# A change to a kernel

A Trainium2 kernel in raw Bass. Each change is traced through the code before it is run; then its result is given, and at the end why.

## The inputs

From the reference program:

~~~python
D_MODEL = 1024
BATCH = 1
SEQ = 256
DEPTH = 2
CHUNK = 64
EPS = 1e-6
HG_HEADS = 4
HG_DK = 128
HG_DV = 128
HG_WIDTH = HG_HEADS * HG_DV
SW_HEADS = 8
KV_HEADS = 2
GROUP = SW_HEADS // KV_HEADS
HEAD_DIM = 64
SW_WIDTH = SW_HEADS * HEAD_DIM
KV_WIDTH = KV_HEADS * HEAD_DIM
WINDOW = 128
W_CHUNKS = WINDOW // CHUNK
IN_WIDTH = 4 * HG_WIDTH + SW_WIDTH + 2 * KV_WIDTH + 2 * D_MODEL
D_FF = 3584
N_EXPERTS = 8
TOP_K = 2
N_DENSE = (DEPTH + 1) // 2
N_MOE = DEPTH // 2
PLE_DIM = 256
kernel_name = "hybrid_hgrn2_swa_moe_trunk"
_drawn_inputs = setup_inputs
def setup_inputs(seed: int = 0) -> dict:
    key = jax.random.key(seed)
    ks = jax.random.split(key, 24)
    f32 = jnp.float32
    def nrm(k, shape, fan_in):
        return jax.random.normal(k, shape, f32) * fan_in ** -0.5
    def gain(k, shape):
        return 1.0 + 0.02 * jax.random.normal(k, shape, f32)
    return {
        "x": jax.random.normal(ks[0], (BATCH, SEQ, D_MODEL), f32),
        "p": jax.random.normal(ks[1], (DEPTH, BATCH, SEQ, PLE_DIM), f32),
        "lb_logits": jax.random.normal(ks[2], (DEPTH, HG_WIDTH), f32),
        "g_mix": gain(ks[3], (DEPTH, D_MODEL)),
        "w_in": nrm(ks[4], (DEPTH, D_MODEL, IN_WIDTH), D_MODEL),
        "q_norm": gain(ks[5], (DEPTH, HEAD_DIM)),
        "k_norm": gain(ks[6], (DEPTH, HEAD_DIM)),
        "sinks": 0.5 * jax.random.normal(ks[7], (DEPTH, SW_HEADS), f32),
        "hgrn_norm": gain(ks[8], (DEPTH, HG_WIDTH)),
        "w_pa": nrm(ks[9], (DEPTH, HG_WIDTH, D_MODEL), HG_WIDTH),
        "w_pb": nrm(ks[10], (DEPTH, SW_WIDTH, D_MODEL), SW_WIDTH),
        "w_o": nrm(ks[11], (DEPTH, D_MODEL, D_MODEL), D_MODEL),
        "g_ffn": gain(ks[12], (DEPTH, D_MODEL)),
        "w_dense_gate": nrm(ks[13], (N_DENSE, D_MODEL, D_FF), D_MODEL),
        "w_dense_up": nrm(ks[14], (N_DENSE, D_MODEL, D_FF), D_MODEL),
        "w_dense_down": nrm(ks[15], (N_DENSE, D_FF, D_MODEL), D_FF),
        "w_router": nrm(ks[16], (N_MOE, D_MODEL, N_EXPERTS), D_MODEL),
        "w_moe_gate": nrm(ks[17], (N_MOE, N_EXPERTS, D_MODEL, D_FF), D_MODEL),
        "w_moe_up": nrm(ks[18], (N_MOE, N_EXPERTS, D_MODEL, D_FF), D_MODEL),
        "w_moe_down": nrm(ks[19], (N_MOE, N_EXPERTS, D_FF, D_MODEL), D_FF),
        "g_ple": gain(ks[20], (DEPTH, D_MODEL)),
        "w_ple_gate": nrm(ks[21], (DEPTH, D_MODEL, D_MODEL), D_MODEL),
        "w_ple_up": nrm(ks[22], (DEPTH, PLE_DIM, D_MODEL), PLE_DIM),
    }
def setup_inputs(seed=0):
    import zlib
    import numpy as np
    out = dict(_drawn_inputs(seed))
    spreads = {}
    factors = {'q_norm': 6.389, 'k_norm': 3.697, 'sinks': 8.0, 'g_ple': 8.0}
    for name, (base, spread) in spreads.items():
        noise = np.random.default_rng([zlib.crc32(name.encode()), seed]).standard_normal(out[name].shape)
        drawn = base * np.exp(spread * noise) if base else spread * noise
        out[name] = __import__('jax').numpy.asarray(drawn.astype(out[name].dtype))
    for name, factor in factors.items():
        out[name] = (out[name] * factor).astype(out[name].dtype)
    return out
~~~

## The kernel

This version passes the check below. Parts that the changes do not touch are left out, as marked.

~~~python
from contextlib import ExitStack
import concourse.bass as bass
from concourse import mybir
ALU = mybir.AluOpType
ACT = mybir.ActivationFunctionType
F32 = mybir.dt.float32
F32R = mybir.dt.float32r
I32 = mybir.dt.int32
U8 = mybir.dt.uint8
AX_X = mybir.AxisListType.X
P = 128
BANK = 512
EPS = 1e-6
CHUNK = 64
HEADS = 4
SW_HEADS = 8
KV_HEADS = 2
HEAD_DIM = 64
TOP_K = 2
RAW_SLOTS = 6
SLOTS = 3
UNIT = 2048
MASKED = -1e30
F_LEAST = 1e-19
def build_trunk(nc, x_in, p_in, lb_logits, g_mix, w_in, q_norm, k_norm, sinks, hgrn_norm, w_pa, w_pb, w_o,
                g_ffn, w_dense_gate, w_dense_up, w_dense_down, w_router, w_moe_gate, w_moe_up, w_moe_down,
                g_ple, w_ple_gate, w_ple_up, out):
    _, SEQ, D = x_in.shape
    DEPTH = p_in.shape[0]
# ... lines 30 to 33 left out
    TILES = SEQ // P
    KD = D // P
    HW = HEADS * P
    SW = SW_HEADS * HEAD_DIM
    KV = KV_HEADS * HEAD_DIM
    STEPS = D_FF // BANK
    EXTRA = 3
    ITEMS = EXPERTS + EXTRA + 1
    assert DEPTH == 2 and TILES == 2 and D == 1024 and HW == BANK and SW == BANK and D_FF % BANK == 0
    assert PLE == 2 * P and TOP_K * SEQ < (EXTRA + 1) * (P + 1) and KV * 2 == 256
# ... lines 44 to 46 left out
    F, Q, G, QA, KVA, I, GATES = range(7)
    IN_COLUMNS = [(HW, BANK), (0, BANK), (3 * HW, BANK), (4 * HW, BANK), (4 * HW + SW, 2 * KV), (2 * HW, BANK)]
    COLUMN_BANK = [4, 2, 0, 2, 0, 2, 0, 0, 0, 0]
    IN_COLUMNS += [(4 * HW + SW + 2 * KV + c * BANK, BANK) for c in range(2 * D // BANK)]
    OUTS = len(IN_COLUMNS) * TILES
    PER_STEP = 2 * KD * BANK // UNIT + BANK // P * D // UNIT
    G_UNITS = KD * BANK // UNIT
    D_UNITS = BANK // P * D // UNIT
    PER_ITEM = STEPS * PER_STEP
    assert PER_ITEM % SLOTS == 0 and PER_ITEM % RAW_SLOTS == 0
    def in_units(layer):
        units = []
        for c0, width in IN_COLUMNS:
            per = UNIT // width
            for k0 in range(0, KD, per):
                units.append(rows(w_in[layer], k0, per)[:, :, c0:c0 + width])
        return units
    def wide_units(w):
        return [rows(w, k0, UNIT // D) for k0 in range(0, w.shape[0] // P, UNIT // D)]
    MIX_UNITS = [in_units(i) + wide_units(w_pa[i]) + wide_units(w_pb[i]) + wide_units(w_o[i]) for i in range(DEPTH)]
    PLE_UNITS = [wide_units(w_ple_gate[i]) + wide_units(w_ple_up[i]) for i in range(DEPTH)]
    IN_UNITS = len(in_units(0))
    COLUMN_UNIT = [sum(KD * width // UNIT for _, width in IN_COLUMNS[:c]) for c in range(len(IN_COLUMNS) + 1)]
    GATE_UNITS = D * D // P // UNIT
    PA_AT, PB_AT = IN_UNITS, IN_UNITS + 2
    WO_AT = IN_UNITS + 4
    def column_units(w, step):
        return [rows(w, k0, UNIT // BANK)[:, :, step * BANK:(step + 1) * BANK]
                for k0 in range(0, KD, UNIT // BANK)]
    def down_units(w, step):
        kt = BANK // P
        return [rows(w, step * kt + k0, UNIT // D) for k0 in range(0, kt, UNIT // D)]
# ... lines 79 to 83 left out
                units += down_units(down, s - 1)
        return units + down_units(down, STEPS - 1)
    DENSE_UNITS = mixer_units(w_dense_gate[0], w_dense_up[0], w_dense_down[0])
    MIX0 = 0
    DENSE0 = len(MIX_UNITS[0])
    PLE0 = DENSE0 + len(DENSE_UNITS)
    MIX1 = PLE0 + len(PLE_UNITS[0])
    UP1 = MIX1 + len(MIX_UNITS[1])
    MOE = UP1 + 1
    MIX_AT = [MIX0, MIX1]
# ... lines 94 to 99 stand in the diff
    OUT_BANK = [2, 2, 6]
    NORM_BANK = [0, 0, 4]
    def item_gate(s):
        return 0 if s == 0 else 2 * G_UNITS + (s - 1) * PER_STEP
    def item_up(s):
        return item_gate(s) + G_UNITS
    def item_down(s):
        return item_up(s + 1) + G_UNITS if s + 1 < STEPS else PER_ITEM - D_UNITS
    with ExitStack() as ctx:
        def sb(name, shape, dt=F32):
            return ctx.enter_context(nc.sbuf_tensor(name, shape, dt))
        def sem(name):
            return ctx.enter_context(nc.semaphore(name))
        raw = sb("raw", [P, RAW_SLOTS, UNIT])
        w_hi = sb("w_hi", [P, SLOTS, UNIT], F32R)
        w_lo = sb("w_lo", [P, SLOTS, UNIT], F32R)
        x = sb("x", [P, TILES, D])
        normed = sb("normed", [P, TILES, D])
        hT = [sb("hT_hi", [P, KD, SEQ], F32R), sb("hT_lo", [P, KD, SEQ], F32R)]
        inner = [sb("inner_hi", [P, 4 * SEQ], F32R), sb("inner_lo", [P, 4 * SEQ], F32R)]
# ... lines 120 to 125 left out
        act = [wide[:, n * BANK:(n + 1) * BANK] for n in range(2)]
# ... lines 127 to 136 left out
        att = normed.rearrange("p t n -> p (t n)")
# ... lines 138 to 143 left out
        qbT = qk_mem[:, 0:1024].rearrange("p (h t) -> p h t", h=HEADS)
# ... lines 145 to 149 left out
        ident = sb("ident", [P, P])
# ... lines 151 to 158 left out
        before = sb("before", [P, EXPERTS, EXPERTS])
        param_rows = sb("param_rows", [P, P])
        params = sb("params", [P, P])
        lb = sb("lb", [P, DEPTH, HEADS])
        lb_rest = sb("lb_rest", [P, DEPTH, HEADS])
        lb_tmp = sb("lb_tmp", [P, 6, HEADS])
        sink_row = sb("sink_row", [P, DEPTH, SW_HEADS])
        router_parts = sb("router_parts", [P, KD, 2, EXPERTS], F32R)
        router = deep[:, 0:KD * EXPERTS].rearrange("p (k e) -> p k e", k=KD)
        scratch = [score_mem[:, n * P:(n + 1) * P] for n in range(2)]
        minus_half = sb("minus_half", [P, 32])
        sumsq = sb("sumsq", [P, TILES])
# ... lines 171 to 189 left out
        over = sb("over", [P, EXPERTS])
        over_before = sb("over_before", [P, EXPERTS])
        extra_of = sb("extra_of", [P, EXTRA, EXPERTS])
        item_place = sb("item_place", [P, TILES, ITEMS])
        item_gate_w = sb("item_gate_w", [P, TILES, ITEMS])
        item_expert = sb("item_expert", [P, ITEMS])
        item_expert_i = sb("item_expert_i", [P, ITEMS], I32)
        n_items = sb("n_items", [P, 1])
        n_items_i = sb("n_items_i", [P, 1], I32)
        ps = ctx.enter_context(nc.psum_tensor("ps", [P, 8, BANK], F32))
# ... lines 200 to 209 stand in the diff
        pool_constants = sem("pool_constants")
        vector_constants = sem("vector_constants")
        params_transposed = sem("params_transposed")
        params_ready = sem("params_ready")
        lb_exps = sem("lb_exps")
        lb_diffs = sem("lb_diffs")
        vector_step = sem("vector_step")
        pool_step = sem("pool_step")
        squares_ready = sem("squares_ready")
        rstd_ready = sem("rstd_ready")
        normed_ready = sem("normed_ready")
        x_transposed = sem("x_transposed")
# ... lines 222 to 226 left out
        hT_high = sem("hT_high")
        hT_ready = sem("hT_ready")
# ... lines 229 to 299 left out
        ple_up_taken = sem("ple_up_taken")
        stored = sem("stored")
        MIX_GAIN, FFN_GAIN, PLE_GAIN = 0, DEPTH * KD, 2 * DEPTH * KD
        HGRN_GAIN = 3 * DEPTH * KD
        LB_AT = HGRN_GAIN + DEPTH * HEADS
        Q_GAIN = LB_AT + DEPTH * HEADS
        K_GAIN = Q_GAIN + DEPTH
        PARAM_ROWS = K_GAIN + DEPTH
        PARAM_DMAS = 3 + 2 + 4
        block = ctx.enter_context(nc.Block())
# ... lines 310 to 333 stand in the diff
            def load_p(layer):
                sp.dma_start(p_tok[:, :, :], p_in[layer, 0].rearrange("(t p) d -> p t d", p=P)).then_inc(p_loaded, 16)
            load_p(0)
            for n, source in list(enumerate(MIX_UNITS[0] + DENSE_UNITS + PLE_UNITS[0]))[2:]:
                load_unit(n, source)
            sp.wait_ge(p_transposed, 1)
            load_p(1)
            for n, source in enumerate(MIX_UNITS[1] + PLE_UNITS[1][GATE_UNITS:]):
                load_unit(MIX1 + n, source)
            for n, source in enumerate(mixer_units(w_moe_gate[0, 0], w_moe_up[0, 0], w_moe_down[0, 0])):
                load_unit(MOE + n, source)
            sp.wait_ge(routed, 1)
            count = sp.value_load(n_items_i[0:1, 0:1], min_val=EXPERTS, max_val=EXPERTS + EXTRA)
            with sp.Fori(1, count) as t:
                e = sp.value_load(item_expert_i[0:1, bass.ds(t, 1)], min_val=0, max_val=EXPERTS - 1)
                def expert(w):
                    return w[0, bass.ds(e, 1), :, :].rearrange("e k n -> (e k) n")
                for n, source in enumerate(mixer_units(expert(w_moe_gate), expert(w_moe_up), expert(w_moe_down))):
                    load_unit(MOE + n, source, t)
            for n, source in enumerate(PLE_UNITS[1][:GATE_UNITS]):
                load_unit(MOE + n, source, count)
            for t in range(TILES):
                sp.wait_ge(x_updated, TILES * 4 + t + 1)
                sp.dma_start(out[0, t * P:(t + 1) * P, :], x[:, t, :]).then_inc(stored, 16)
            sp.wait_ge(stored, 16 * TILES)
        @block.gpsimd
        def _(pool):
# ... lines 361 to 372 left out
            def norm_rstd(n):
                pool.wait_ge(squares_ready, TILES * (n + 1))
                link(nc.gpsimd.tensor_scalar(meansq[:, :], sumsq[:, :], 1.0 / D, EPS, ALU.mult, ALU.add))
                nc.gpsimd.tensor_tensor(rstd[:, :], meansq[:, :], minus_half[:, 0:TILES], ALU.pow).then_inc(rstd_ready, 1)
            def heads_rstd(n, heads, width):
                pool.wait_ge(head_sums, n + 1)
                link(nc.gpsimd.tensor_scalar(head_meansq[:, 0:heads], head_sumsq[:, 0:heads], 1.0 / width, EPS,
                                             ALU.mult, ALU.add))
                nc.gpsimd.tensor_tensor(head_rstd[:, 0:heads], head_meansq[:, 0:heads], minus_half[:, 0:heads],
                                        ALU.pow).then_inc(head_rstds, 1)
            for layer in range(DEPTH):
                norm_rstd(3 * layer)
                heads_rstd(2 * layer, TILES * (SW_HEADS + KV_HEADS), HEAD_DIM)
                heads_rstd(2 * layer + 1, TILES * HEADS, P)
# ... lines 387 to 389 left out
        def _(act_e):
            split = [0]
            def keep_up(used, items=0, end=None):
                while split[0] < (used + SLOTS if end is None else min(used + SLOTS, end)):
                    n = split[0]
                    act_e.wait_ge(raw_filled[n % RAW_SLOTS], 16 * (n // RAW_SLOTS + 1) + items * (16 * PER_ITEM // RAW_SLOTS))
                    if n >= SLOTS:
                        act_e.wait_ge(units_used, n - SLOTS + 1 + items * PER_ITEM)
                    nc.scalar.activation(w_hi[:, n % SLOTS, :], raw[:, n % RAW_SLOTS, :], ACT.Copy).then_inc(high_ready, 1)
                    split[0] += 1
            def take_p(layer):
                act_e.wait_ge(p_transposed, layer + 1)
                nc.scalar.activation(inner[0][:, 0:PLE * TILES], banks(P_BANK[layer]), ACT.Copy).then_inc(pT_high, 1)
            def norm(n, gain, used, items=0):
                for k in range(KD):
                    if k % 2 == 0:
                        act_e.wait_ge(x_transposed, 4 * n + k // 2 + 1)
                    nc.scalar.activation(hT[0][:, k, :], banks(NORM_BANK[n % 3] + k // 2)[:, k % 2 * SEQ:(k % 2 + 1) * SEQ],
                                         ACT.Copy, scale=params[:, gain + k:gain + k + 1]).then_inc(hT_high, 1)
                if n == 4:
                    take_p(1)
                else:
                    keep_up(used, items, END if n == 5 else None)
                for t in range(TILES):
                    nc.scalar.activation(normed[:, t, :], x[:, t, :], ACT.Square,
                                         accum_out=sumsq[:, t:t + 1]).then_inc(squares_ready, 1)
                keep_up(used, items, END if n == 5 else None)
            def mixer(layer):
                base = MIX_AT[layer]
                tasks = len(TASKS) * layer
                def take(c, dst, func, of_heads=False):
                    used = base + COLUMN_UNIT[c + 1]
                    keep_up(used - 1)
                    act_e.wait_ge(units_used, used)
                    for t in range(TILES):
# ... lines 425 to 427 left out
                        nc.scalar.activation(dst(t), src, func, scale=rstd[:, t:t + 1]).then_inc(proj_taken, 1)
                def take_gates(c):
                    take(c, lambda t: branch[:, t, (c - GATES) * BANK:(c - GATES + 1) * BANK], ACT.Copy)
                def level_exp(j):
                    act_e.wait_ge(level_exponents, layer * LEVEL_COUNT + j + 1)
                    nc.scalar.activation(level_tile[j % 2], level_tile[j % 2], ACT.Exp).then_inc(level_exps, 1)
                def softmax_exp(a):
                    _, h0, heads = TASKS[a]
                    act_e.wait_ge(sw_max_ready, tasks + a + 1)
                    nc.scalar.activation(sw_sink[:, h0:h0 + heads], sw_sink[:, h0:h0 + heads], ACT.Exp)
                    keys = 1024 // heads
                    for h in range(heads):
                        last = nc.scalar.activation(sw_s[:, h * keys:(h + 1) * keys], sw_s[:, h * keys:(h + 1) * keys],
                                                    ACT.Exp, bias=sw_negmax[:, h0 + h:h0 + h + 1],
                                                    accum_out=sw_sum[:, h0 + h:h0 + h + 1])
                    last.then_inc(sw_probs, 1)
                def take_probs(a):
                    act_e.wait_ge(sw_probs_transposed, tasks + a + 1)
                    nc.scalar.activation(sw_pT, banks(2, 2), ACT.Copy).then_inc(sw_pT_ready, 1)
                act_e.wait_ge(rstd_ready, 3 * layer + 1)
# ... lines 448 to 450 left out
                act_e.wait_ge(f_clamped, layer + 1)
# ... lines 452 to 456 left out
                act_e.wait_ge(proj_taken, layer * OUTS + TILES * (KVA + 1))
                nc.scalar.activation(sw_sq[:, :, :], qkv[:, :, 0:SW + KV], ACT.Square).then_inc(sw_squares, 1)
# ... lines 459 to 474 left out
                act_e.wait_ge(hgrn_out, TILES * (layer + 1))
                nc.scalar.activation(level_tile[0], banks(TRA, 2), ACT.Square).then_inc(hgrn_squares, 1)
# ... lines 477 to 480 left out
                act_e.wait_ge(ya_transposed, layer + 1)
                g0 = HGRN_GAIN + layer * HEADS
                for h in range(HEADS):
                    nc.scalar.activation(innerT[0][:, h, :], banks(GATE, 2)[:, h * SEQ:(h + 1) * SEQ], ACT.Copy,
                                         scale=params[:, g0 + h:g0 + h + 1]).then_inc(yaT_high, 1)
# ... lines 486 to 488 left out
                for h in range(2):
                    act_e.wait_ge(yb_transposed, 2 * layer + h + 1)
                    nc.scalar.activation(hT[0][:, 2 * h:2 * h + 2, :], banks(GATE + h).rearrange("p (h t) -> p h t", h=2),
                                         ACT.Copy).then_inc(ybT_high, 1)
# ... lines 493 to 496 left out
                for g in range(4):
                    act_e.wait_ge(merged_transposed, 4 * layer + g + 1)
                    nc.scalar.activation(hT[0][:, 2 * g:2 * g + 2, :], banks(g).rearrange("p (k t) -> p k t", k=2),
                                         ACT.Copy).then_inc(mergedT_high, 1)
                keep_up(base + WO_AT + GATE_UNITS - 1)
            def dense():
                act_e.wait_ge(rstd_ready, 2)
                for s in range(STEPS):
                    keep_up(DENSE0 + item_gate(s) + G_UNITS - 1)
                    act_e.wait_ge(units_used, DENSE0 + item_gate(s) + G_UNITS)
                    for t in range(TILES):
                        nc.scalar.activation(act[t], banks(4 + t), ACT.Silu, scale=rstd[:, t:t + 1]).then_inc(silu_done, 1)
                    keep_up(DENSE0 + (item_down(s - 1) + D_UNITS if s else item_up(s) + G_UNITS) - 1)
                    for t in range(TILES):
                        act_e.wait_ge(act_transposed, TILES * s + t + 1)
                        nc.scalar.activation(innerT[0][:, :, t * P:(t + 1) * P], banks(6 + t).rearrange("p (k t) -> p k t", k=4),
                                             ACT.Copy).then_inc(actT_high, 1)
                keep_up(PLE0 - 1)
            def take_ple_up(t):
                if t == 0:
                    act_e.wait_ge(ple_up_tile0, 1)
                else:
                    act_e.wait_ge(units_used, UP1 + 1)
                nc.scalar.activation(ple_up[:, t, :], banks(2 * t, 2), ACT.Copy).then_inc(ple_up_taken, 1)
            def experts():
                act_e.wait_ge(rstd_ready, 5)
                for t in range(TILES):
                    nc.scalar.activation(normed[:, t, :], x[:, t, :], ACT.Copy, scale=rstd[:, t:t + 1]).then_inc(normed_ready, 1)
                act_e.wait_ge(top_ready, 1)
# ... lines 526 to 528 left out
                def gathered_high(count):
                    for k in range(KD):
                        if k % 4 == 0:
                            act_e.wait_ge(gathered, count * 2 + (k // 4 - 1))
                        nc.scalar.activation(hT[0][:, k, 0:P], banks(GATE, 2)[:, k * P:(k + 1) * P], ACT.Copy,
                                             scale=params[:, FFN_GAIN + KD + k:FFN_GAIN + KD + k + 1]).then_inc(gatheredT_high, 1)
                gathered_high(1)
                keep_up(MOE)
                act_e.wait_ge(routed, 1)
                count = act_e.value_load(n_items_i[0:1, 0:1], min_val=EXPERTS, max_val=EXPERTS + EXTRA)
                with act_e.Fori(0, count) as t:
                    def actT_high_part(s):
                        act_e.wait_ge(item_act_transposed, t * STEPS + s + 1)
                        nc.scalar.activation(innerT[0][:, :, 0:P], banks(TRA).rearrange("p (k t) -> p k t", k=4),
                                             ACT.Copy).then_inc(item_actT_high, 1)
                    for s in range(STEPS):
                        keep_up(MOE + item_gate(s) + G_UNITS, t)
                        act_e.wait_ge(units_used, t * PER_ITEM + MOE + item_gate(s) + G_UNITS)
# ... lines 547 to 554 left out
                    for half in range(2):
                        if half == 0:
                            act_e.wait_ge(item_y_done, t + 1)
                        else:
                            act_e.wait_ge(units_used, t * PER_ITEM + MOE + PER_ITEM)
                        nc.scalar.activation(y_item[:, half * BANK:(half + 1) * BANK], banks(half),
                                             ACT.Copy).then_inc(item_y_taken, 1)
                    keep_up(MOE + PER_ITEM, t)
                split[0] -= PER_ITEM
                return count
            def embedding(layer, items=0):
                base, end = (PLE0, None) if layer == 0 else (MOE, END)
                norm(3 * layer + 2, PLE_GAIN + layer * KD, base, items)
                if layer == 0:
                    take_p(0)
                nc.scalar.activation(lb_tmp[:, 0, :], ones[:, 0:HEADS], ACT.Sigmoid)
                keep_up(base + GATE_UNITS - 1, items, end)
                act_e.wait_ge(rstd_ready, 3 * layer + 3)
                for t in range(TILES):
                    if layer and t == 0:
                        act_e.wait_ge(out_tile0, OUT_PRODUCTS)
                    else:
# ... lines 577 to 587 stand in the diff
            act_e.wait_ge(lb_diffs, 1)
            nc.scalar.activation(lb_tmp[:, 1:3, :], lb_tmp[:, 1:3, :], ACT.Exp).then_inc(lb_exps, 1)
            mixer(0)
            norm(1, FFN_GAIN, DENSE0)
            dense()
            embedding(0)
            norm(3, MIX_GAIN + KD, MIX1)
            mixer(1)
            norm(4, FFN_GAIN + KD, UP1)
            embedding(1, experts())
        @block.vector
        def _(dve):
# ... lines 600 to 604 left out
            split = [0]
            def keep_up(used, items=0, end=None):
                while split[0] < (used + SLOTS if end is None else min(used + SLOTS, end)):
                    n = split[0]
                    dve.wait_ge(high_ready, n + 1 + items * PER_ITEM)
                    nc.vector.tensor_tensor(w_lo[:, n % SLOTS, :], raw[:, n % RAW_SLOTS, :],
                                            w_hi[:, n % SLOTS, :].bitcast(F32), ALU.subtract).then_inc(low_ready, 1)
                    split[0] += 1
            def low(part, full, cols):
                return nc.vector.tensor_tensor(part[1][cols], full, part[0][cols].bitcast(F32), ALU.subtract)
            def first_constants():
                dve.wait_ge(pool_constants, 1)
                nc.vector.tensor_tensor(ident[:, :], int_a, int_b, ALU.is_equal).then_inc(vector_constants, 1)
                dve.wait_ge(params_transposed, 1)
                nc.vector.memset(sw_mask[:, :], 0.0)
                nc.vector.tensor_copy(params[:, 0:PARAM_ROWS], banks(TRB)[:, 0:PARAM_ROWS]).then_inc(params_ready, 1)
                dve.wait_ge(params_ready, 1)
            def constants():
# ... lines 623 to 627 left out
                nc.vector.tensor_copy(masks[:, 0, :], ident[:, :])
                link(nc.vector.tensor_tensor(int_a, int_a, int_b, ALU.bitwise_xor))
                link(nc.vector.tensor_copy(scratch[0], int_a))
                link(nc.vector.tensor_tensor(scratch[0], scratch[0], later[:, :], ALU.mult))
                for n, half in enumerate(LEVELS):
                    link(nc.vector.tensor_scalar(scratch[1], scratch[0], float(half), None, ALU.is_ge))
                    link(nc.vector.scalar_tensor_tensor(masks[:, 1 + n, :], scratch[0], float(2 * half), scratch[1],
                                                        ALU.is_lt, ALU.mult))
                keep_up(MIX0 + 1)
                dve.wait_ge(router_high, 1)
                nc.vector.tensor_tensor(router_parts[:, :, 1, :], router[:, :, :], router_parts[:, :, 0, :].bitcast(F32), ALU.subtract)
                l0 = params[:, LB_AT:LB_AT + HEADS]
                l1 = params[:, LB_AT + HEADS:LB_AT + 2 * HEADS]
                link(nc.vector.tensor_tensor(lb_tmp[:, 0, :], l0, l1, ALU.max))
                nc.vector.tensor_tensor(lb_tmp[:, 1, :], l0, lb_tmp[:, 0, :], ALU.subtract)
                nc.vector.tensor_tensor(lb_tmp[:, 2, :], l1, lb_tmp[:, 0, :], ALU.subtract).then_inc(lb_diffs, 1)
# ... lines 644 to 646 left out
                link(nc.vector.tensor_tensor(lb_tmp[:, 4, :], lb_tmp[:, 1, :], lb_tmp[:, 3, :], ALU.mult))
                link(nc.vector.tensor_tensor(lb_tmp[:, 5, :], lb_tmp[:, 2, :], lb_tmp[:, 3, :], ALU.mult))
# ... lines 649 to 652 left out
            def norm_low(n, gain):
                for k in range(KD):
                    dve.wait_ge(hT_high, KD * n + k // 2 * 2 + 2)
                    last = nc.vector.scalar_tensor_tensor(hT[1][:, k, :],
                                                          banks(NORM_BANK[n % 3] + k // 2)[:, k % 2 * SEQ:(k % 2 + 1) * SEQ],
                                                          params[:, gain + k:gain + k + 1], hT[0][:, k, :].bitcast(F32),
                                                          ALU.mult, ALU.subtract)
                    if k % 2:
                        last.then_inc(hT_ready, 1)
# ... lines 662 to 685 left out
            def weigh(layer, j):
# ... lines 687 to 690 left out
                nc.vector.tensor_tensor(ev[:, :, 1, :], ev[:, :, 1, :], qv[:, :, 1, :], ALU.mult).then_inc(level_ready, 1)
# ... lines 692 to 711 left out
            def softmax_max(layer, a):
# ... lines 713 to 723 left out
                nc.vector.tensor_tensor(sw_sink[:, hs], sink, sw_max[:, hs], ALU.subtract).then_inc(sw_max_ready, 1)
            def attention_norm(layer, a):
# ... lines 726 to 732 left out
                nc.vector.tensor_tensor(qkv[:, t, h0 * HEAD_DIM:h0 * HEAD_DIM + width].rearrange("p (h d) -> p h d", d=HEAD_DIM),
                                        banks(OUT_BANK[a])[:, 0:width].rearrange("p (h d) -> p h d", d=HEAD_DIM),
                                        sw_recip[:, hs].unsqueeze(2).to_broadcast([P, heads, HEAD_DIM]),
                                        ALU.mult).then_inc(yb_ready, 1)
            def mixer(layer):
# ... lines 738 to 765 left out
                nc.vector.reduce_sum(head_sumsq[:, 0:20].rearrange("p (t h) -> p t h", t=TILES),
                                     sw_sq[:, :, :].rearrange("p t (h d) -> p t h d", d=HEAD_DIM), AX_X).then_inc(head_sums, 1)
# ... lines 768 to 770 left out
                for t in range(TILES):
                    v = qkv[:, t, 0:SW + KV].rearrange("p (h d) -> p h d", d=HEAD_DIM)
                    nc.vector.tensor_tensor(v, v, head_rstd[:, 10 * t:10 * t + 10].unsqueeze(2).to_broadcast([P, 10, HEAD_DIM]),
                                            ALU.mult).then_inc(qk_normed, 1)
                level_step(layer, 3)
                dve.wait_ge(qk_transposed, layer + 1)
                nc.vector.tensor_scalar(kbT, banks(0)[:, 0:SEQ], params[:, K_GAIN + layer:K_GAIN + layer + 1],
                                        None, ALU.mult).then_inc(qkT_ready, 1)
                nc.vector.tensor_scalar(qbT.rearrange("p h t -> p (h t)"), banks(2, 2),
                                        params[:, Q_GAIN + layer:Q_GAIN + layer + 1], HEAD_DIM ** -0.5,
                                        ALU.mult, ALU.mult).then_inc(qkT_ready, 1)
# ... lines 782 to 799 left out
                for t in range(TILES):
                    for h in range(HEADS):
                        cols = slice(h * P, (h + 1) * P)
# ... lines 803 to 811 left out
                for h in range(HEADS):
                    dve.wait_ge(yaT_high, HEADS * layer + h // 2 * 2 + 2)
# ... lines 814 to 840 left out
                for g in range(4):
                    dve.wait_ge(mergedT_high, 4 * layer + g + 1)
                    low(hT, banks(g).rearrange("p (k t) -> p k t", k=2),
                        (slice(None), slice(2 * g, 2 * g + 2))).then_inc(mergedT_ready, 1)
# ... lines 845 to 851 left out
            def dense():
                dve.wait_ge(rstd_ready, 2)
                for s in range(STEPS):
                    keep_up(DENSE0 + item_up(s) + G_UNITS - 1)
                    dve.wait_ge(units_used, DENSE0 + item_up(s) + G_UNITS)
                    for t in range(TILES):
                        dve.wait_ge(silu_done, TILES * s + t + 1)
                        nc.vector.scalar_tensor_tensor(act[t], banks(6 + t), rstd[:, t:t + 1], act[t],
                                                       ALU.mult, ALU.mult).then_inc(act_ready, 1)
                    keep_up(DENSE0 + (item_down(s - 1) + D_UNITS if s else item_up(s) + G_UNITS) - 1)
                    for t in range(TILES):
                        dve.wait_ge(actT_high, TILES * s + t + 1)
                        low(innerT, banks(6 + t).rearrange("p (k t) -> p k t", k=4),
                            (slice(None), slice(None), slice(t * P, (t + 1) * P))).then_inc(actT_ready, 1)
                keep_up(PLE0 - 1)
                add_to_x(0, 2, PLE0)
            def route():
# ... lines 869 to 881 left out
                nc.vector.tensor_tensor(gate_w[:, :, :], logits[:, :, :], top[:, :].unsqueeze(2).to_broadcast([P, TILES, EXPERTS]),
                                        ALU.subtract).then_inc(top_ready, 1)
# ... lines 884 to 939 left out
            def gathered_low(count):
                g0 = FFN_GAIN + KD
                for k in range(KD):
                    dve.wait_ge(gatheredT_high, (count - 1) * KD + k // 4 * 4 + 4)
                    last = nc.vector.scalar_tensor_tensor(hT[1][:, k, 0:P], banks(GATE, 2)[:, k * P:(k + 1) * P],
                                                          params[:, g0 + k:g0 + k + 1], hT[0][:, k, 0:P].bitcast(F32),
                                                          ALU.mult, ALU.subtract)
                    if k % 4 == 3:
                        last.then_inc(gatheredT_ready, 1)
            def experts():
                route()
                gathered_low(1)
                make_pick_gates(slice(0, 1))
                keep_up(MOE - 1)
                count = dve.value_load(n_items_i[0:1, 0:1], min_val=EXPERTS, max_val=EXPERTS + EXTRA)
                with dve.Fori(0, count) as t:
                    def actT_low_part(s):
                        dve.wait_ge(item_actT_high, t * STEPS + s + 1)
                        low(innerT, banks(TRA).rearrange("p (k t) -> p k t", k=4),
                            (slice(None), slice(None), slice(0, P))).then_inc(item_actT, 1)
                    for s in range(STEPS):
                        keep_up(MOE + item_gate(s) + G_UNITS, t)
                        if s == 0:
                            dve.wait_ge(pick_transposed, t + 1)
                            nc.vector.tensor_copy(spread, banks(TRB)[:, 0:SEQ]).then_inc(spread_ready, 1)
# ... lines 965 to 969 left out
                        nc.vector.tensor_tensor(act[s % 2], act[s % 2], banks(UP), ALU.mult).then_inc(item_act, 1)
# ... lines 971 to 978 left out
                    for half in range(2):
                        dve.wait_ge(item_combined, t * 2 + half + 1)
                        for n in range(TILES):
                            xv = x[:, n, half * BANK:(half + 1) * BANK]
                            last = nc.vector.tensor_tensor(xv, xv, banks((2 if n == 0 else TRA) + half), ALU.add)
                        last.then_inc(item_added[half], 1)
                split[0] -= PER_ITEM
                return count
            def split_p(layer):
                dve.wait_ge(pT_high, layer + 1)
                low(inner, banks(P_BANK[layer]), (slice(None), slice(0, PLE * TILES))).then_inc(pT_ready, 1)
            def embedding(layer, items=0):
                base, end = (PLE0, None) if layer == 0 else (MOE, END)
                norm_low(3 * layer + 2, PLE_GAIN + layer * KD)
                keep_up(base, items, end)
                if layer == 0:
                    split_p(0)
                keep_up(base + GATE_UNITS - 1, items, end)
                for t in range(TILES):
                    if layer == 0 and t == 0:
                        dve.wait_ge(out_tile0, 3)
                    elif layer == 0:
                        dve.wait_ge(units_used, base + GATE_UNITS + 1)
                    dve.wait_ge(ple_gate_ready, TILES * layer + t + 1)
# ... lines 1003 to 1011 stand in the diff
            norm_low(1, FFN_GAIN)
            keep_up(DENSE0)
            dense()
            embedding(0)
            norm_low(3, MIX_GAIN + KD)
            keep_up(MIX1)
            mixer(1)
            norm_low(4, FFN_GAIN + KD)
            split_p(1)
            keep_up(UP1)
            embedding(1, experts())
        @block.tensor
# ... lines 1024 to 1030 stand in the diff
                return nc.tensor.matmul(o, x_parts[1][x_cols], parts[0], start=False, stop=last)
            def mm(o, lhsT, rhs, start, stop):
                return nc.tensor.matmul(o, lhsT, rhs, start=start, stop=stop)
            def transpose_tokens(src, bank, done, ready, ready_at, ready_step=1):
                for t in range(TILES):
                    pe.wait_ge(ready, ready_at + (t + 1) * ready_step)
                    for k in range(KD):
                        last = nc.tensor.transpose(banks(bank + k // 2)[:, k % 2 * SEQ + t * P:k % 2 * SEQ + (t + 1) * P],
                                                   src[:, t, k * P:(k + 1) * P], ident[:, :])
                        if t and k % 2:
                            last.then_inc(done, 1)
            def columns(k, t):
                return (slice(None), k, slice(t * P, (t + 1) * P))
            def flip_p(layer):
                pe.wait_ge(p_loaded, 16 * (layer + 1))
                for k in range(PLE // P):
                    for t in range(TILES):
                        last = nc.tensor.transpose(banks(P_BANK[layer])[:, k * SEQ + t * P:k * SEQ + (t + 1) * P],
                                                   p_tok[:, t, k * P:(k + 1) * P], ident[:, :])
                last.then_inc(p_transposed, 1)
            pT = [a[:, :].rearrange("p (k t) -> p k t", k=4) for a in inner]
            def wide_unit(base, u, n_units, x_parts, bank0, items=0, ready=None, ready_at=0, tile0_done=None):
# ... lines 1053 to 1057 left out
                for kk, t in order:
                    k = 2 * u + kk
                    for half in range(2):
                        last = products(banks(bank0 + 2 * t + half), x_parts, columns(k, t), base + u, D, kk,
                                        slice(half * BANK, (half + 1) * BANK), k == 0, k == 2 * n_units - 1, items)
# ... lines 1063 to 1065 left out
            def column_unit(n0, u, width, bank0, norm=None):
                per = UNIT // width
                for k in range(u * per, (u + 1) * per):
                    if norm is not None and k % 2 == 0:
                        pe.wait_ge(hT_ready, 4 * norm + k // 2 + 1)
                    for t in range(TILES):
                        last = products(banks(bank0 + t)[:, 0:width], hT, columns(k, t), n0 + u, width, k % per,
                                        slice(0, width), k == 0, k == KD - 1)
# ... lines 1074 to 1260 left out
            def route():
                flip_p(1)
                for k in range(KD):
                    if k % 2 == 0:
                        pe.wait_ge(hT_ready, 16 + k // 2 + 1)
# ... lines 1266 to 1286 left out
            def experts():
# ... lines 1288 to 1294 left out
                with pe.Fori(0, count) as t:
# ... lines 1296 to 1303 left out
                    def flip(s):
                        pe.wait_ge(item_act, t * STEPS + s + 1)
                        for k in range(4):
                            last = nc.tensor.transpose(banks(TRA)[:, k * P:(k + 1) * P], act[s % 2][:, k * P:(k + 1) * P],
                                                       ident[:, :])
                        last.then_inc(item_act_transposed, 1)
                    def down_tile(s, k, half):
                        return products(banks(half), innerT, columns(k, 0), MOE + item_down(s) + k // 2, D, k % 2,
                                        slice(half * BANK, (half + 1) * BANK), s == 0 and k == 0, s == STEPS - 1 and k == 3, t)
                    for s in range(STEPS):
# ... lines 1314 to 1318 left out
                        else:
                            pe.wait_ge(item_added[1], t + 1)
                            pe.wait_ge(pick_gates_ready, t + 1)
                            for n in range(TILES):
                                last = nc.tensor.transpose(banks(TRB)[:, n * P:(n + 1) * P], pick_gate[:, n, :], ident[:, :])
# ... lines 1324 to 1347 left out
                    for half in range(2):
                        pe.wait_ge(item_y_taken, t * 2 + half + 1)
                        for n in range(TILES):
                            last = mm(banks((2 if n == 0 else TRA) + half), spread[:, n * P:(n + 1) * P],
                                      y_item[:, half * BANK:(half + 1) * BANK], True, True)
                        last.then_inc(item_combined, 1)
                return count
            def embedding(layer, count=0):
                n = 3 * layer + 2
                base = PLE0 if layer == 0 else MOE
                for u in range(GATE_UNITS):
                    wide_unit(base, u, GATE_UNITS, hT, 0, count, ready=hT_ready, ready_at=4 * n,
                              tile0_done=out_tile0 if layer and u == GATE_UNITS - 1 else None)
                    if layer == 0 and u == 0:
                        pe.wait_ge(hT_ready, 4 * n + 4)
                        flip_p(layer)
                if layer == 0:
# ... lines 1365 to 1374 stand in the diff
            transpose_tokens(x, 4, x_transposed, x_updated, 2)
            embedding(0)
            pe.wait_ge(ple_gate_ready, TILES)
            transpose_tokens(x, 0, x_transposed, x_updated, 4)
            mixer(1)
            transpose_tokens(x, 0, x_transposed, x_updated, 6)
            count = experts()
            for k in range(KD):
                if k % 4 == 0:
                    pe.wait_ge(item_added[k // 4], count + k // 4)
                if k == 0:
                    pe.wait_ge(gatheredT_ready, count * 2 + 2)
                for t in range(TILES):
                    last = nc.tensor.transpose(banks(4 + k // 2)[:, k % 2 * SEQ + t * P:k % 2 * SEQ + (t + 1) * P],
                                               x[:, t, k * P:(k + 1) * P], ident[:, :])
                if k % 2:
                    last.then_inc(x_transposed, 1)
            embedding(1, count)
_INS = ["x", "p", "lb_logits", "g_mix", "w_in", "q_norm", "k_norm", "sinks", "hgrn_norm", "w_pa", "w_pb", "w_o",
        "g_ffn", "w_dense_gate", "w_dense_up", "w_dense_down", "w_router", "w_moe_gate", "w_moe_up", "w_moe_down",
        "g_ple", "w_ple_gate", "w_ple_up"]
# ... lines 1396 to 1411 left out
~~~

## The check

Each version is built for the chip and then run in the instruction-level simulator with its race detector on. The run must end, and the outputs must be finite and agree with the reference within bounds. A version can fail by a data race, a semaphore race, a deadlock, NaN or inf, wrong values, a read of memory that it has not written, or a refusal by the build. The simulator fills memory that was never written with NaN and refuses most reads of bytes that still belong to an earlier tile.

## Change 1, to the kernel above

~~~diff
--- before.py
+++ after.py
@@ -94,6 +94,7 @@
     END = MOE + GATE_UNITS
     LEVEL_HALF = [64, 32, 16, 8, 4, 2, 1, 128]
     LEVEL_COUNT = len(LEVEL_HALF)
+    FIRST_PARTS = UNIT // BANK
     TASKS = [(0, 0, 8), (1, 0, 4), (1, 4, 4)]
     OUT_PRODUCTS = 5
     P_BANK = [4, 7]
@@ -200,10 +201,13 @@
         GATE, UP, TRA, TRB = 4, 5, 6, 7
         def banks(b, n=1):
             return ps[:, b:b + n, :].rearrange("p b n -> p (b n)")
-        x_loaded = sem("x_loaded")
+        x_loaded = [sem(f"x{t}_loaded") for t in range(TILES)]
         params_loaded = sem("params_loaded")
         p_loaded = sem("p_loaded")
         raw_filled = [sem(f"raw{s}_filled") for s in range(RAW_SLOTS)]
+        first_filled = [sem(f"first{k}_filled") for k in range(FIRST_PARTS - 1)]
+        first_high = sem("first_high")
+        first_low = sem("first_low")
         high_ready = sem("high_ready")
         low_ready = sem("low_ready")
         units_used = sem("units_used")
@@ -310,24 +314,16 @@
         @block.sync
         def _(sp):
             for t in range(TILES):
-                sp.dma_start(x[:, t, :], x_in[0, t * P:(t + 1) * P, :]).then_inc(x_loaded, 16)
+                sp.dma_start(x[:, t, :], x_in[0, t * P:(t + 1) * P, :]).then_inc(x_loaded[t], 16)
             def load_unit(n, source, items=0):
                 if n >= RAW_SLOTS:
                     sp.wait_ge(low_ready, n - RAW_SLOTS + 1 + items * PER_ITEM)
                 k = source.shape[1]
                 dst = raw[:, n % RAW_SLOTS, :].rearrange("p (k n) -> p k n", k=k)
                 sp.dma_start(dst, source).then_inc(raw_filled[n % RAW_SLOTS], 16)
-            load_unit(0, MIX_UNITS[0][0])
-            for base, w in ((MIX_GAIN, g_mix), (FFN_GAIN, g_ffn), (PLE_GAIN, g_ple)):
-                sp.dma_start(param_rows[base:base + DEPTH * KD, :],
-                             w.rearrange("l (k p) -> (l k) p", p=P)).then_inc(params_loaded, 16)
-            for base, w in ((HGRN_GAIN, hgrn_norm), (LB_AT, lb_logits)):
-                sp.dma_start(param_rows[base:base + DEPTH * HEADS, :],
-                             w.rearrange("l (h p) -> (l h) p", p=P)).then_inc(params_loaded, 16)
-            for base, w in ((Q_GAIN, q_norm), (K_GAIN, k_norm)):
-                for half in range(2):
-                    sp.dma_start(param_rows[base:base + DEPTH, half * HEAD_DIM:(half + 1) * HEAD_DIM],
-                                 w).then_inc(params_loaded, 16)
+            for k in range(FIRST_PARTS):
+                sp.dma_start(raw[:, 0, k * BANK:(k + 1) * BANK], MIX_UNITS[0][0][:, k, :]).then_inc(
+                    raw_filled[0] if k == FIRST_PARTS - 1 else first_filled[k], 16)
             load_unit(1, MIX_UNITS[0][1])
             sp.dma_start(router[:, :, :], w_router[0].rearrange("(k p) e -> p k e", p=P)).then_inc(router_loaded, 16)
             sp.dma_start(sink_row[:, :, :], sinks.unsqueeze(0).to_broadcast([P, DEPTH, SW_HEADS])).then_inc(router_loaded, 16)
@@ -577,11 +573,40 @@
                         act_e.wait_ge(units_used, base + GATE_UNITS + items * PER_ITEM)
                     nc.scalar.activation(ple_gate[:, t, :], banks(2 * t, 2), ACT.Sigmoid,
                                          scale=rstd[:, t:t + 1]).then_inc(ple_gate_ready, 1)
+            def load_params():
+                for base, w in ((MIX_GAIN, g_mix), (FFN_GAIN, g_ffn), (PLE_GAIN, g_ple)):
+                    act_e.dma_start(param_rows[base:base + DEPTH * KD, :],
+                                    w.rearrange("l (k p) -> (l k) p", p=P)).then_inc(params_loaded, 16)
+                for base, w in ((HGRN_GAIN, hgrn_norm), (LB_AT, lb_logits)):
+                    act_e.dma_start(param_rows[base:base + DEPTH * HEADS, :],
+                                    w.rearrange("l (h p) -> (l h) p", p=P)).then_inc(params_loaded, 16)
+                for base, w in ((Q_GAIN, q_norm), (K_GAIN, k_norm)):
+                    for half in range(2):
+                        act_e.dma_start(param_rows[base:base + DEPTH, half * HEAD_DIM:(half + 1) * HEAD_DIM],
+                                        w).then_inc(params_loaded, 16)
+            def first_high_part(k):
+                act_e.wait_ge(raw_filled[0] if k == FIRST_PARTS - 1 else first_filled[k], 16)
+                cols = slice(k * BANK, (k + 1) * BANK)
+                nc.scalar.activation(w_hi[:, 0, cols], raw[:, 0, cols], ACT.Copy).then_inc(
+                    high_ready if k == FIRST_PARTS - 1 else first_high, 1)
+            load_params()
             act_e.wait_ge(pool_constants, 1)
             nc.scalar.activation(lb_tmp[:, 0, :], ones[:, 0:HEADS], ACT.Copy)
-            keep_up(MIX0 + 1 - SLOTS)
+            first_high_part(0)
             act_e.wait_ge(params_ready, 1)
-            norm(0, MIX_GAIN, MIX0)
+            for k in range(KD):
+                if k % 2 == 0:
+                    act_e.wait_ge(x_transposed, k // 2 + 1)
+                nc.scalar.activation(hT[0][:, k, :], banks(NORM_BANK[0] + k // 2)[:, k % 2 * SEQ:(k % 2 + 1) * SEQ],
+                                     ACT.Copy, scale=params[:, MIX_GAIN + k:MIX_GAIN + k + 1]).then_inc(hT_high, 1)
+                if k % 2 and k // 2 + 1 < FIRST_PARTS:
+                    first_high_part(k // 2 + 1)
+            split[0] = 1
+            keep_up(MIX0)
+            for t in range(TILES):
+                nc.scalar.activation(normed[:, t, :], x[:, t, :], ACT.Square,
+                                     accum_out=sumsq[:, t:t + 1]).then_inc(squares_ready, 1)
+            keep_up(MIX0)
             act_e.wait_ge(router_loaded, 32)
             nc.scalar.activation(router_parts[:, :, 0, :], router[:, :, :], ACT.Copy).then_inc(router_high, 1)
             keep_up(MIX0 + 1)
@@ -1003,9 +1028,27 @@
                     up = ple_up[:, t, :] if layer else banks(4 + 2 * t, 2)
                     link(nc.vector.tensor_tensor(ple_gate[:, t, :], ple_gate[:, t, :], up, ALU.mult))
                     nc.vector.tensor_tensor(x[:, t, :], x[:, t, :], ple_gate[:, t, :], ALU.add).then_inc(x_updated, 1)
+            def first_low_part(k):
+                if k == FIRST_PARTS - 1:
+                    dve.wait_ge(high_ready, 1)
+                else:
+                    dve.wait_ge(first_high, k + 1)
+                cols = slice(k * BANK, (k + 1) * BANK)
+                nc.vector.tensor_tensor(w_lo[:, 0, cols], raw[:, 0, cols], w_hi[:, 0, cols].bitcast(F32),
+                                        ALU.subtract).then_inc(low_ready if k == FIRST_PARTS - 1 else first_low, 1)
             first_constants()
-            keep_up(MIX0 + 1 - SLOTS)
-            norm_low(0, MIX_GAIN)
+            first_low_part(0)
+            for k in range(KD):
+                dve.wait_ge(hT_high, k // 2 * 2 + 2)
+                last = nc.vector.scalar_tensor_tensor(hT[1][:, k, :],
+                                                      banks(NORM_BANK[0] + k // 2)[:, k % 2 * SEQ:(k % 2 + 1) * SEQ],
+                                                      params[:, MIX_GAIN + k:MIX_GAIN + k + 1], hT[0][:, k, :].bitcast(F32),
+                                                      ALU.mult, ALU.subtract)
+                if k % 2:
+                    last.then_inc(hT_ready, 1)
+                    if k // 2 + 1 < FIRST_PARTS:
+                        first_low_part(k // 2 + 1)
+            split[0] = 1
             keep_up(MIX0)
             constants()
             mixer(0)
@@ -1024,7 +1067,9 @@
         def _(pe):
             def products(o, x_parts, x_cols, n, width, k, cols, first, last, items=0):
                 parts = [a[:, n % SLOTS, :].rearrange("p (k n) -> p k n", n=width)[:, k, cols] for a in (w_hi, w_lo)]
-                if k == 0:
+                if n == 0 and k < FIRST_PARTS - 1:
+                    pe.wait_ge(first_low, k + 1)
+                elif k == 0 or n == 0:
                     pe.wait_ge(low_ready, n + 1 + items * PER_ITEM)
                 nc.tensor.matmul(o, x_parts[0][x_cols], parts[0], start=first, stop=False)
                 nc.tensor.matmul(o, x_parts[0][x_cols], parts[1], start=False, stop=False)
@@ -1365,10 +1410,17 @@
                     pe.wait_ge(pT_ready, 1)
                     wide_unit(base + GATE_UNITS, 0, 1, pT, 4, tile0_done=out_tile0)
             pe.wait_ge(vector_constants, 1)
-            pe.wait_ge(params_loaded, 16 * PARAM_DMAS)
-            nc.tensor.transpose(banks(TRB)[:, 0:PARAM_ROWS], param_rows[0:PARAM_ROWS, :],
-                                ident[0:PARAM_ROWS, 0:PARAM_ROWS]).then_inc(params_transposed, 1)
-            transpose_tokens(x, 0, x_transposed, x_loaded, 0, 16)
+            for t in range(TILES):
+                pe.wait_ge(x_loaded[t], 16)
+                for k in range(KD):
+                    last = nc.tensor.transpose(banks(k // 2)[:, k % 2 * SEQ + t * P:k % 2 * SEQ + (t + 1) * P],
+                                               x[:, t, k * P:(k + 1) * P], ident[:, :])
+                    if t and k % 2:
+                        last.then_inc(x_transposed, 1)
+                if t == 0:
+                    pe.wait_ge(params_loaded, 16 * PARAM_DMAS)
+                    nc.tensor.transpose(banks(TRB)[:, 0:PARAM_ROWS], param_rows[0:PARAM_ROWS, :],
+                                        ident[0:PARAM_ROWS, 0:PARAM_ROWS]).then_inc(params_transposed, 1)
             mixer(0)
             transpose_tokens(x, 0, x_transposed, x_updated, 0)
             dense()
~~~

### Trace

1. The diff, hunk by hunk.
- `FIRST_PARTS = UNIT // BANK` = 4.
- Semaphores: `x_loaded` becomes a list of two. `first_filled` (three), `first_high` and `first_low` are added.
- SP: each x DMA increments its own semaphore. Unit 0 arrives as four DMAs into `raw[:, 0, ...]`. The nine parameter DMAs leave this queue.
- ACT: `load_params` issues those nine DMAs. `first_high_part` and an unrolled norm 0 replace `keep_up(MIX0 + 1 - SLOTS)` and `norm(0, ...)`. `split[0] = 1` is set by hand.
- DVE: `first_low_part` and an unrolled `norm_low(0, ...)`; `split[0] = 1`.
- PE: `products` waits differently for n == 0. The parameter transpose (bank 7) moves between the x transposes of t = 0 and t = 1 (banks 0 to 3).

2. Shapes of unit 0. The first entry of `IN_COLUMNS` is `(HW, BANK)`, so per = 2048 // 512 = 4, and unit 0 holds k 0..3 at width 512. `MIX_UNITS[0][0][:, k, :]` is [128, 512], and its destination `raw[:, 0, k*512:(k+1)*512]` is [128, 512]. The old load used `rearrange("p (k n) -> p k n", k=4)`, so row block k landed at the same columns. All 2048 columns are covered by k = 0..3, so no bytes stay unwritten.

3. Could one semaphore stand for several DMAs in flight? Parts 0, 1 and 2 raise `first_filled[0..2]` to 16 each, and part 3 raises `raw_filled[0]` to 16. The Trainium skill's DMA page warns that two DMAs sharing a semaphore can fill each other's count. Here each part has its own, and `first_high_part(k)` waits for exactly that one. The next increment of `raw_filled[0]` is unit 6, behind `sp.wait_ge(low_ready, 6 - 6 + 1)`. ACT then expects 16 * (6 // 6 + 1) = 32 = 16 + 16. The count agrees.

4. Does unit 6 overwrite raw slot 0 while parts are still being read? `low_ready` reaches 1 from `first_low_part(3)`, the last of the four subtractions. The skill's PSUM page calls the VectorE and ScalarE queues strict FIFO, and an increment attached to an engine instruction fires on its completion, so parts 0..2 are behind it on DVE. ACT's reads of all four parts precede `high_ready` 1, for which `dve.wait_ge(high_ready, 1)` waits. Slot 0 is free by then.

5. ACT trips of norm 0.
- Before the loop: part 0, `first_high` = 1.
- k = 1: `hT_high` = 2, then part 1, `first_high` = 2.
- k = 3: part 2, `first_high` = 3.
- k = 5: 5 // 2 + 1 = 3 < 4, so part 3, `high_ready` = 1.
- k = 7: 4 < 4 is false.

Every part is made once. Then `split[0] = 1; keep_up(MIX0)` makes units 1 and 2, with `high_ready` 2 and 3 and `raw_filled[1]`, `raw_filled[2]` at 16. The old sequence also had one unit made before the norm, so later counts are unchanged.

6. DVE trips. Part 0 waits `first_high` >= 1. At k = 1 `hT_ready` = 1, then part 1 waits `first_high` >= 2, which ACT gives after k = 1. At k = 3, part 2 waits for 3. At k = 5, part 3 waits `high_ready` >= 1. `hT_ready` ends at 4, as `norm_low` left it, and `low_ready` is 1. `keep_up(MIX0)` then waits `high_ready` 2 and 3. `first_low` totals 3, from one engine. No count drifts.

7. PE on unit 0: does each matmul wait for its part? `column_unit` passes `k % per`: 0, 1, 2 wait `first_low` >= 1, 2, 3, and k = 3 falls to `elif k == 0 or n == 0`, so `low_ready` >= 1. Unit 1 has n = 1, k = 0 and waits `low_ready` >= 2. Could n == 0 occur elsewhere? The other bases shown (DENSE0, PLE0, MIX1, UP1, MOE) are all positive. `w_hi` part k is covered too, since DVE waited for ACT before `first_low`. The slice `[:, k, cols]` in width-512 view is exactly the part's columns.

8. Is there a cycle of waits? PE needs `vector_constants` and `x_loaded[0]`, then `params_loaded` >= 144 (3 + 2 + 4 = 9 DMAs of 16), all issued by ACT as its first work without any wait. DVE then copies `params` from bank 7 and raises `params_ready`. ACT, having waited only for `pool_constants` and `first_filled[0]`, proceeds. DVE's part 0 needs `first_high` 1, which ACT raises before waiting on `params_ready`. PE's t = 1 transposes wait only for `x_loaded[1]`. The chain has one direction.

9. Parameter rows: 16 + 16 + 16 + 8 + 8 + 2 + 2 = 68 rows, all written by the nine DMAs, with the Q and K gains in two 64-column halves. They are plain copies, which the DMA page allows from the ACT queue (HWDGE). `wait_ge(params_loaded, 144)` is the full sum, so no partial count is trusted.

10. PSUM banks. Could ACT read bank 0 while PE still writes it? `x_transposed` is raised only for t = 1 and odd k; value 1 comes after k = 1 at t = 1, when every write of bank 0 has been issued, and PE completes in program order. DVE reads bank k//2 only after `hT_high` covers both its halves, with ACT then on the next bank. PE's F product starts in bank 4 (`COLUMN_BANK[0] = 4`). DVE's read of bank 7 is raced by no one: PE writes banks 0..3 after it, and the mixer needs `hT_ready`, which follows `params_ready`. Bank use stays disjoint.

11. x and `normed`. Square reads x after ACT's wait `x_transposed` >= 4, reached only after PE has waited for both `x_loaded[0]` and `x_loaded[1]`. Square comes after the hT copies and a `keep_up`, in the old order. Any other use of `x_loaded` or the left-out int buffers cannot be seen; the printed uses are all converted.

12. Legality. ACT.Copy writes an F32R slice and DVE subtracts with `w_hi[...].bitcast(F32)`, the same operand types as `keep_up`. Slices start at 2048-byte multiples. None of the new ACT or DVE instructions reads a result of its own engine without a semaphore: parts read `raw` and the other engine's `w_hi`.

13. Weighing. No fault was found. The riskiest new access is PE's read of `w_hi` and `w_lo` slot 0 in parts before the unit is complete; `pe.wait_ge(first_low, k + 1)`, behind `dve.wait_ge(first_high, k + 1)`, closes it. The reuse of raw slot 0 is closed by the increment on the last part. The forecast is a pass, with the residual doubt in unseen lines.

Verdict before the run: it passes the check (chance of passing: 90 in 100).

### Result

The version passed the check. It also gave the right result on a Trainium2 chip.

## Why change 1 passed

A near version failed with a data race:

~~~text
PsumBankConflict: PSUM bank conflict (core 0): DVE READ(ps) and the earlier Activation READ(ps) both use PSUM bank 0, partitions 0-31, and nothing orders them: the earlier instruction is Activation instruction #13 and engine DVE is only synchronized with Activation instructions through #12.
Prior Instruction I-738 : ACT Activation out=[dt.float32r@hT_hi_set+256:[[2048, 128], [1, 256]]] in=[dt.float32@ps_set+256:[[4096, 128], [1, 256]], 0, dt.float32@params_set+1:[[128, 128], [1, 1]], 0] func=ActivationFunctionType.Copy  update:S[hT_high]++1
[cut]
~~~

From that version to this one:

~~~diff
--- before.py
+++ after.py
@@ -1040,5 +1040,5 @@
             first_low_part(0)
             for k in range(KD):
-                dve.wait_ge(hT_high, k + 1)
+                dve.wait_ge(hT_high, k // 2 * 2 + 2)
                 last = nc.vector.scalar_tensor_tensor(hT[1][:, k, :],
                                                       banks(NORM_BANK[0] + k // 2)[:, k % 2 * SEQ:(k % 2 + 1) * SEQ],
~~~

The place where the near version broke is the hand-unrolled norm 0 on the Vector engine. Each PSUM bank holds two `k` slices of `SEQ` = 256 columns, so ACT and DVE read the same bank at different columns. `dve.wait_ge(hT_high, k // 2 * 2 + 2)` holds DVE until ACT has finished both halves: 2 for `k` = 0 and 1, 4 for `k` = 2 and 3, 8 for the last pair. ACT's later PSUM reads in this loop are then in other banks. `norm_low` in the passing kernel has the same wait.

The near version waited `k + 1`. At `k` = 0 that is 1, so DVE could read bank 0 while ACT's `k` = 1 copy, `ps_set+256` into `hT_hi_set+256`, still read it. The message names that copy as Activation instruction #13, with DVE synchronized only through #12.

The rule comes from the message and from the Trainium skill's PSUM page: two engines may not access one bank and 32-partition quadrant at once, reads against reads included, even at disjoint columns. By that page the near version's overlap would risk `PSUM_COLLISION` on a chip; no chip run of that version is shown. The changed kernel was run on one, and gave the right result.

The trace in hindsight. Step 10 decided it: DVE "reads bank k//2 only after `hT_high` covers both its halves". It did not quote `k // 2 * 2 + 2` or say that two reads can conflict, which is the fault of the near version. Steps 3 to 7 close the split of unit 0: three parts on `first_low`, the last on `low_ready`. Step 8 closes the waits, with the nine parameter DMAs giving 144. Step 11 left other uses of `x_loaded` and the left-out int buffers open; the pass and the chip result settle that doubt for this run.

To carry over. When a helper loop is unrolled to interleave other work, check that each wait still covers the whole PSUM bank the other engine reads, not only the columns the next instruction needs.
